# A change to a kernel

A Trainium2 kernel in raw Bass. Each change is traced through the code before it is run; then its result is given, and at the end why.

## The inputs

From the reference program:

~~~python
D_MODEL = 1024
BATCH = 1
SEQ = 256
DEPTH = 1
DEC_BATCH = 8
DEC_SEQ = 1
PAST_LEN = 2048
PAGE_SIZE = 128
POOL_WIDTH = 1024
POOL_WINDOWS = (2, 4, 8, 16)
POOL_GROUPS = len(POOL_WINDOWS)
POOL_GROUP_WIDTH = POOL_WIDTH // POOL_GROUPS
POOL_BUF = max(POOL_WINDOWS) - 1
RET_HEADS = 4
RET_QK_DIM = D_MODEL // RET_HEADS
RET_V_DIM = 2 * D_MODEL // RET_HEADS
RET_QK_WIDTH = RET_HEADS * RET_QK_DIM
RET_V_WIDTH = RET_HEADS * RET_V_DIM
RET_CHUNK = 128
ROPE_BASE = 10000.0
IN_SIZES = (POOL_WIDTH, RET_QK_WIDTH, RET_QK_WIDTH, RET_V_WIDTH, RET_V_WIDTH, D_MODEL, D_MODEL)
IN_WIDTH = sum(IN_SIZES)
IN_SPLITS = tuple(int(s) for s in np.cumsum(IN_SIZES)[:-1])
N_EXPERTS = 32
TOP_K = 4
D_EXPERT = D_MODEL
SWIGLU_LIMIT = 7.0
SWIGLU_ALPHA = 1.702
N_MOD = 6
EPS = 1e-6
kernel_name = "pool_retention_moe_adaln_decode_step"
_drawn_inputs = setup_inputs
def setup_inputs(seed: int = 0) -> dict:
    key = jax.random.key(seed)
    ks = jax.random.split(key, 24)
    f32 = jnp.float32
    D, E, F = D_MODEL, N_EXPERTS, D_EXPERT
    def nrm(k, shape, scale):
        return jax.random.normal(k, shape, f32) * scale
    return {
        "x_prompt": nrm(ks[0], (BATCH, SEQ, D), 1.0),
        "x_sample": nrm(ks[1], (DEC_BATCH, DEC_SEQ, D), 1.0),
        "c_prompt": nrm(ks[2], (BATCH, D), 1.0),
        "c_sample": nrm(ks[3], (DEC_BATCH, D), 1.0),
        "state_pool": nrm(ks[4], (DEPTH, DEC_BATCH, POOL_BUF, POOL_WIDTH), 1.0),
        "state_ret": nrm(ks[5], (DEPTH, DEC_BATCH, RET_HEADS, RET_QK_DIM, RET_V_DIM), 1.0),
        "w_ada": nrm(ks[6], (DEPTH, D, N_MOD * D), 0.5 * D ** -0.5),
        "b_ada": nrm(ks[7], (DEPTH, N_MOD * D), 0.02),
        "norm1_g": 1.0 + nrm(ks[8], (DEPTH, D), 0.1),
        "w_in": nrm(ks[9], (DEPTH, D, IN_WIDTH), D ** -0.5),
        "w_pool": nrm(ks[10], (DEPTH, POOL_GROUPS, POOL_GROUP_WIDTH, POOL_GROUP_WIDTH), POOL_GROUP_WIDTH ** -0.5),
        "pool_scale": 1.0 + nrm(ks[11], (DEPTH, POOL_WIDTH), 0.1),
        "w_up_pool": nrm(ks[12], (DEPTH, POOL_WIDTH, D), POOL_WIDTH ** -0.5),
        "w_up_ret": nrm(ks[13], (DEPTH, RET_V_WIDTH, D), RET_V_WIDTH ** -0.5),
        "w_out": nrm(ks[14], (DEPTH, D, D), D ** -0.5),
        "norm2_g": 1.0 + nrm(ks[15], (DEPTH, D), 0.1),
        "w_router": nrm(ks[16], (DEPTH, D, E), D ** -0.5),
        "b_router": nrm(ks[17], (DEPTH, E), 0.01),
        "w_expert_in": nrm(ks[18], (DEPTH, E, D, 2 * F), D ** -0.5),
        "b_expert_in": nrm(ks[19], (DEPTH, E, 2 * F), 0.01),
        "w_expert_out": nrm(ks[20], (DEPTH, E, F, D), F ** -0.5),
        "b_expert_out": nrm(ks[21], (DEPTH, E, D), 0.01),
        "final_norm_g": 1.0 + nrm(ks[22], (D,), 0.1),
    }
def setup_inputs(seed=0):
    import zlib
    import numpy as np
    out = dict(_drawn_inputs(seed))
    spreads = {}
    factors = {'pool_scale': 2.763, 'b_router': 7.716, 'b_expert_in': 29.991, 'b_expert_out': 36.611}
    for name, (base, spread) in spreads.items():
        noise = np.random.default_rng([zlib.crc32(name.encode()), seed]).standard_normal(out[name].shape)
        drawn = base * np.exp(spread * noise) if base else spread * noise
        out[name] = __import__('jax').numpy.asarray(drawn.astype(out[name].dtype))
    for name, factor in factors.items():
        out[name] = (out[name] * factor).astype(out[name].dtype)
    return out
~~~

## The kernel

This version passes the check below. Parts that the changes do not touch are left out, as marked.

~~~python
from contextlib import ExitStack
import numpy as np
import concourse.bass as bass
from concourse import mybir
F32 = mybir.dt.float32
F32R = mybir.dt.float32r
BF16 = mybir.dt.bfloat16
U32 = mybir.dt.uint32
I32 = mybir.dt.int32
ALU = mybir.AluOpType
ACT = mybir.ActivationFunctionType
AX = mybir.AxisListType.X
P = 128
D = 1024
KC = D // P
TP, TS = 256, 8
T = TP + TS
NB = 1 + TS
COL = 512
HEADS, QK, VD = 4, 256, 512
# ... lines 21 to 23 left out
WINDOWS = (2, 4, 8, 16)
BUF = 15
E = 32
TOPK = 4
LIMIT, ALPHA, EPS = 7.0, 1.702, 1e-6
# ... lines 29 to 40 left out
EARLY_STATES = 4
LATE_STATES = (6, 7, 4, 5)
V_TURNED = (4, 7, 5, 6)
RING = 3
# ... lines 45 to 48 left out
SLOTS = 32
SIDES = P // SLOTS
QUARTER = D // SIDES
OVERS = 8
ITEMS = E + T * TOPK // SLOTS
# ... lines 54 to 62 stand in the diff
CONST = {}
_at = 0
# ... lines 65 to 71 stand in the diff
EARLY_W = CONST["ones"][0] + P
def constant_table():
    t = np.zeros((P, CONST_W), np.float32)
    def put(name, a):
        a = np.asarray(a, np.float32).reshape(a.shape[0], -1)
        t[:a.shape[0], CONST[name][0]:CONST[name][0] + a.shape[1]] = a
    pos = np.concatenate([np.arange(TP), np.full(TS, PAST)]).astype(np.float32)
    inv = np.power(np.float32(10000.0), -np.arange(P, dtype=np.float32) / np.float32(P)).astype(np.float32)
    ang = (inv[:, None] * pos[None, :]).astype(np.float32)
    put("cos", np.cos(ang))
    put("sin", np.sin(ang))
    lg = np.log(1.0 - 2.0 ** (-5.0 - np.arange(HEADS)))
    j, i = np.arange(P)[:, None], np.arange(TP)[None, :]
    put("decay", np.stack([np.where(i >= j, np.exp(g * np.maximum(i - j, 0)), 0.0) for g in lg], 1))
    put("kdecay", np.stack([np.exp(g * (TP - 1 - (np.arange(P) + P * a))) for a in range(2) for g in lg], 1))
    put("ident", np.eye(P))
    put("upper", np.triu(np.ones((P, P)), 1))
    put("ones", np.ones((P, P)))
    put("sel", np.repeat((np.arange(96)[:, None] % GROUP == np.arange(TS)[None, :])[:, :, None], P, 2))
    put("eye8", np.tile(np.eye(TS).reshape(1, -1), (P, 1)))
    put("iota", np.tile(np.arange(P), (P, 1)))
    put("cntinv", np.tile(np.stack([1.0 / np.minimum(w, np.arange(TP) + 1) for w in WINDOWS]).reshape(1, -1), (P, 1)))
    put("selc", np.concatenate([np.eye(NB)[:, :1].repeat(TP, 1), np.eye(NB)[:, 1:]], 1))
    token = np.arange(P)[:, None] + P * np.arange(3)[None, :]
    put("iota3", np.where(token[:, :, None] < T, np.arange(E)[None, None, :], -1.0))
# ... lines 97 to 102 stand in the diff
def trunk_kernel(nc, x_prompt, x_sample, c_prompt, c_sample, state_pool, state_ret, w_ada, b_ada, norm1_g, w_in,
                 w_pool, pool_scale, w_up_pool, w_up_ret, w_out, norm2_g, w_router, b_router, w_expert_in,
                 b_expert_in, w_expert_out, b_expert_out, final_norm_g, consts,
                 y_prompt, y_sample, new_pool_prompt, new_ret_prompt, new_pool_sample, new_ret_sample):
# ... lines 107 to 109 left out
    with ctx:
        top = [(nc.sbuf_base + 63) // 64 * 64]
        def at(name, shape, offset, dt=F32):
            return nc.alloc_sbuf_tensor_at(name, shape, dt, offset=offset)
        def size(shape, dt=F32):
            return (int(np.prod(shape[1:])) * (2 if dt == BF16 else 4) + 31) // 32 * 32
# ... lines 116 to 121 left out
        xT = new("xT", [P, KC, T])
# ... lines 123 to 132 left out
        ring_at = top[0]
# ... lines 134 to 136 left out
        h_at = top[0]
# ... lines 138 to 176 left out
        moe_ring = list(ring) + [new(f"moe_ring{s}", [P, KC, COL]) for s in range(RING, CHUNKS)]
# ... lines 178 to 184 left out
        xg = new("xg", [P, QUARTER])
        xgT = new("xgT", [P, 2, SIDES * SLOTS])
# ... lines 187 to 189 left out
        act = new("act", [2 * SLOTS, COL])
        product = at("product", [P, 3, TOPK, E], top[0])
        glu_g = new("glu_g", [2 * SLOTS, COL])
        glu_l = new("glu_l", [2 * SLOTS, COL])
        glu_s = new("glu_s", [2 * SLOTS, COL])
        ostage = new("ostage", [SLOTS, D])
        assert top[0] <= h_at
        top[0] = h_at
# ... lines 198 to 203 stand in the diff
        assert top[0] <= v_at + 12544
        top[0] = v_at + 12544
        over_n = new("over_n", [E, OVERS])
# ... lines 207 to 216 left out
        gate_side = new("gate_side", [P, QUARTER])
        last_i = new("last_i", [P, 1], I32)
        gate_sample = new("gate_sample", [SIDES * TS, QUARTER])
# ... lines 220 to 223 left out
        sample_sum = new("sample_sum", [SIDES * TS, QUARTER])
        slot_f = new("slot_f", [P, 1])
        zero_h = new("zero_h", [P, COL], BF16)
# ... lines 227 to 232 left out
        g_final = new("g_final", [P, D])
# ... lines 234 to 252 left out
        small = new("small", [P, 16])
# ... lines 254 to 258 left out
        sh_q = new("sh_q", [P, QUARTER])
# ... lines 260 to 262 left out
        v_late = {h: at(f"v_late{h}", [P, 2, VD], ct_at + 4 * CONST[table][0]) for h, table in ((2, "sel"), (3, "cntinv"))}
        late_stage = at("late_stage", [P, len(LATE_STATES), VD], late_at)
        b_full = at("b_full", [96, 2 * D], v_at + 16384)
# ... lines 266 to 274 stand in the diff
            return ct[0:rows, a:a + w]
        ident = const("ident")
        ones = const("ones")
        def over(ap, n):
            return ap.unsqueeze(1).broadcast_to([ap.shape[0], n, ap.shape[1]])
# ... lines 280 to 288 stand in the diff
        samples_ready = sem("samples_ready")
        gate_taken = sem("gate_taken")
        split_prepared, values_split = sem("split_prepared"), sem("values_split")
        mix_in, v_loaded = sem("mix_in"), sem("v_loaded")
# ... lines 293 to 299 left out
        var_ready, std_ready = sem("var_ready"), sem("std_ready")
# ... lines 301 to 306 left out
        v_turned, v_copied = sem("v_turned"), sem("v_copied")
        rotated, mask_ready = sem("rotated"), sem("mask_ready")
        k_turned, k_copied = sem("k_turned"), sem("k_copied")
# ... lines 310 to 316 stand in the diff
        o_squared, o_added, o_summed = sem("o_squared"), sem("o_added"), sem("o_summed")
        o_normed = sem("o_normed")
        pooled_s = sem("pooled_s")
# ... lines 320 to 333 left out
        moe_loaded = [sem(f"moe_loaded{s}") for s in range(CHUNKS)]
        chunk_used = [sem(f"chunk_used{s}") for s in range(CHUNKS)]
# ... lines 336 to 340 left out
        paced = sem("paced")
        lin_ready = sem("lin_ready")
        last_rows_ready = sem("last_rows_ready")
        rows_in, gates_in = sem("rows_in"), sem("gates_in")
        sum_fed, combined = sem("sum_fed"), sem("combined")
        y_squared, y_ready, y_stored = sem("y_squared"), sem("y_ready"), sem("y_stored")
# ... lines 347 to 356 left out
        def spot(i):
            half = slice(4 * (i % 2), 4 * (i % 2) + 4)
# ... lines 359 to 369 left out
        def _(sp):
# ... lines 371 to 392 left out
            def up(dst, ready, src, c):
                sp.dma_start(dst, columns(src, c)).then_inc(ready, 16)
# ... lines 395 to 402 left out
            sp.dma_start(w_mix[:], w_pool[0].rearrange("g (c p) n -> p (g c) n", p=P)).then_inc(mix_in, 16)
# ... lines 404 to 408 left out
            sp.wait_ge(state_ready, EARLY_STATES)
# ... lines 410 to 434 left out
            def expert(e, j):
                if j < 4:
                    src = w_expert_in[0, e, 2 * P * j:2 * P * (j + 1)].rearrange("(p a) n -> p (a n)", a=2)
                else:
                    src = w_expert_out[0, e, COL * (j - 4):COL * (j - 3)].rearrange("(p a) n -> p (a n)", a=4)
                sp.dma_start(moe_ring[j][:].rearrange("p k n -> p (k n)"), src).then_inc(moe_loaded[j], 16)
# ... lines 441 to 448 left out
            expert(0, 0)
            sp.wait_ge(out_ready, KC)
            expert(0, 4)
# ... lines 452 to 469 stand in the diff
        def _(pe):
            def turn(out, in_):
                return nc.tensor.transpose(out, in_, ident[0:in_.shape[0], 0:in_.shape[0]])
# ... lines 473 to 478 left out
            for k in range(KC):
                if k >= 4:
                    pe.wait_ge(x_copied, k - 3)
                for t, (t0, n) in enumerate(TILES):
                    mm = turn(ps[:, k % 4, t0:t0 + n], xtok[0:n, t, k * P:(k + 1) * P])
# ... lines 484 to 536 left out
            def values_turned(first, end):
                for g in range(first, end):
                    c4, t = g // 3, g % 3
                    t0, n = TILES[t]
# ... lines 541 to 565 left out
            def retained(h, half):
# ... lines 567 to 572 left out
                for c in (2 * half, 2 * half + 1):
# ... lines 574 to 576 left out
                    cols = slice(h * VD + c * P, h * VD + (c + 1) * P)
# ... lines 578 to 589 left out
            def spread(n):
                b, h = n // HEADS, n % HEADS
                if n == 0:
                    pe.wait_ge(state_taken, EARLY_STATES)
# ... lines 594 to 610 left out
            def mixed(n):
                g, c = n // 2, n % 2
                if n == 0:
                    pe.wait_ge(mix_in, 16)
# ... lines 615 to 782 left out
            def late_state(n, bank, t):
                h, half = n // 2, n % 2
# ... lines 785 to 799 left out
            pe.wait_ge(state_taken, EARLY_STATES + 1)
# ... lines 801 to 814 left out
            def sums_begun():
                for g in range(SIDES):
                    nc.tensor.matmul(ps[:, ACC + g, :], zero_h[:, 0:P], zero_h[:], start=True, stop=False)
                    for t in range(2):
                        for k in range(2):
                            nc.tensor.matmul(ps[:, ACC + g, t * QUARTER + k * P:t * QUARTER + (k + 1) * P], xT[:, 2 * g + k, t * P:(t + 1) * P], ident, start=False, stop=False)
            def rows_added(t):
                pe.wait_ge(sum_fed, FED_ROWS[t])
                for g in range(SIDES):
                    nc.tensor.matmul(ps[:, ACC + g, t * QUARTER:(t + 1) * QUARTER], ident, y_in[t][:, g * QUARTER:(g + 1) * QUARTER], start=False, stop=False)
            def combine(i):
                pe.wait_ge(sum_fed, FED_OUT[i])
                for t in range(2):
                    for g in range(SIDES):
                        slots = slice(SLOTS * g, SLOTS * (g + 1))
# ... lines 830 to 839 stand in the diff
                    if first and t < 2:
                        pe.wait_ge(rows_ready, 2 * t + 2)
                    elif first:
                        pe.wait_ge(last_rows_ready, 2)
                    for g in range(SIDES):
                        mm = nc.tensor.matmul(side(1, g)[:, 0:QUARTER], picked[0:n, t, 0:SLOTS], rows[0:n, t, g * QUARTER:(g + 1) * QUARTER],
                                              start=(t == 0), stop=(t == 2))
                mm.then_inc(xg_ready, 1)
            def pick(q, e):
                pe.wait_ge(picked_ready, 3 * q + 3)
                for t in range(3):
                    values = slot_v[:, t, 0, :] if e is None else slot_v[:, t, bass.ds(e, 1), :].rearrange("p a b -> p (a b)")
                    mm = nc.tensor.matmul(ps[:, 1, QUARTER:QUARTER + 2], picked[:, t, :], values, start=(t == 0), stop=(t == 2))
# ... lines 853 to 860 left out
            def biases(q):
                pe.wait_ge(bias_sel_ready, q + 1)
                pe.wait_ge(hidden_taken, 2 * q + 2)
                for g in range(SIDES):
                    nc.tensor.matmul(side(0, g), bias_sel[:], bsplit[:, g * COL:(g + 1) * COL], start=True, stop=False)
            def hidden(j, e):
                pe.wait_ge(moe_loaded[j], e * 16 + 16)
                w = moe_ring[j][:].rearrange("p k n -> p (k n)").rearrange("p (a n) -> p a n", a=2)
                for a in range(2):
                    for g in range(SIDES):
                        mm = nc.tensor.matmul(side(0, g), xgT[:, a, j * SLOTS:(j + 1) * SLOTS], w[:, a, g * COL:(g + 1) * COL],
                                              start=False, stop=(j == 3 and a == 1))
                mm.then_inc(chunk_used[j], 1)
            def turn_hidden(q):
                pe.wait_ge(act_ready, q + 1)
                pe.sem_inc(paced, 1)
# ... lines 877 to 883 stand in the diff
                    nc.tensor.matmul(side(2, g)[:, 0:QUARTER], bias_out[:], bsplit_out[:, g * QUARTER:(g + 1) * QUARTER], start=True, stop=False)
                pe.wait_ge(act_taken, q + 1)
                for h in range(2):
# ... lines 887 to 892 stand in the diff
                    mm.then_inc(chunk_used[4 + h], 1)
            late_state(4, 3, 1).then_inc(state_ready, 1)
            pe.wait_ge(state_taken, EARLY_STATES + 2)
# ... lines 896 to 898 left out
            pe.wait_ge(state_taken, EARLY_STATES + 3)
# ... lines 900 to 940 left out
            last = pe.value_load(item_i[0:1, bass.ds(prev + 1, 1)], min_val=0, max_val=E - 1)
# ... lines 942 to 944 left out
            hidden(0, last)
            turn_hidden(prev)
            hidden(1, last)
            pe.wait_ge(sum_fed, FED_SAMPLES[0])
            outward(prev, before)
            hidden(2, last)
# ... lines 951 to 971 stand in the diff
                act_e.dma_start(dst, src).then_inc(ready, 16)
            load(ct[:, 0:EARLY_W], consts[:, 0:EARLY_W], const_in)
            load(rows72[0:48], b_ada[0].rearrange("(a p) -> a p", p=P), vec_in)
# ... lines 975 to 980 left out
            for k in range(KC):
                act_e.wait_ge(x_turned, k + 1)
                nc.scalar.copy(xT[:, k, :], ps[:, k % 4, 0:T]).then_inc(x_copied, 1)
            def squares(base):
                for k in range(KC):
                    if k >= 2:
                        act_e.wait_ge(sq_summed, base + k - 1)
                    nc.scalar.activation(sq[:, k % 2, :], xT[:, k, :], ACT.Square).then_inc(sq_ready, 1)
                act_e.wait_ge(var_ready, 1)
                nc.scalar.activation(rstd[:], rstd[:], ACT.Sqrt).then_inc(std_ready, 1)
# ... lines 991 to 1003 left out
            def take_keys():
                act_e.wait_ge(late_const, 16)
                act_e.wait_ge(rotated, 2)
                for g in range(4):
                    t, hp = g // 2, g % 2
                    act_e.wait_ge(k_turned, g + 1)
                    for h in (2 * hp, 2 * hp + 1):
                        kept = kdec_late[h][:, t, :] if h == HEADS - 1 else kdec[:, t, h * QK:(h + 1) * QK]
                        nc.scalar.activation(kept, ps[:, V_TURNED[g], (h % 2) * QK:(h % 2 + 1) * QK], ACT.Copy,
                                             scale=const("kdecay")[:, t * HEADS + h:t * HEADS + h + 1]).then_inc(k_copied, 1)
# ... lines 1014 to 1040 left out
            def square_heads(first):
                act_e.wait_ge(so_copied, 1)
                for h in (first, first + 1):
                    if h >= 2:
                        act_e.wait_ge(o_summed, h - 1)
                    nc.scalar.activation(o_sq[h % 2][:], projT[:, V0 + 4 * h:V0 + 4 * h + 4, :], ACT.Square).then_inc(o_squared, 1)
# ... lines 1047 to 1085 left out
            act_e.wait_ge(var_ready, 2)
            nc.scalar.activation(o_rs[:], o_rs[:], ACT.Sqrt).then_inc(std_ready, 1)
            act_e.wait_ge(bias_split, 1)
            for k in range(KC):
# ... lines 1090 to 1092 left out
                nc.scalar.activation(xs[:, k, 0:TP], xT[:, k, 0:TP], ACT.Copy, scale=scale2[:, k, 0:1]).then_inc(xs_ready, 1)
                if k < KC - 1:
                    nc.scalar.activation(sq[:, k % 2, :], xT[:, k, :], ACT.Square).then_inc(sq_ready, 1)
            act_e.wait_ge(var_ready, 3)
            nc.scalar.activation(rstd3[:], rstd3[:], ACT.Sqrt).then_inc(std_ready, 1)
            act_e.wait_ge(rstd3_ready, 1)
            for t in range(2):
                for h in range(2):
                    nc.scalar.activation(rows[:, t, h * COL:(h + 1) * COL], ps[:, 2 * t + h, :], ACT.Copy, scale=rstd3[:, t:t + 1]).then_inc(rows_ready, 1)
            def take_late(i, bank):
                act_e.wait_ge(state_ready, EARLY_STATES + i + 1)
                nc.scalar.copy(late_stage[:, i, :], ps[:, bank, :]).then_inc(state_taken, 1)
# ... lines 1105 to 1112 left out
            def squash(q, last=False):
                act_e.wait_ge(chunk_used[3], q + 1)
                nc.scalar.copy(lin[:], ps[2 * SLOTS:P, 0, :]).then_inc(lin_ready, 1)
                act_e.wait_ge(lin_ready, q + 1)
                act_e.sem_inc(hidden_taken, 1)
# ... lines 1118 to 1124 left out
            def take_outward(q):
                act_e.wait_ge(chunk_used[5], q + 1)
# ... lines 1127 to 1134 left out
            act_e.sem_inc(eo_taken, 1)
            def take_scaled(q):
                act_e.wait_ge(chunk_used[5], q + 1)
                act_e.wait_ge(slots_taken, SLOT_STEPS * q + SLOT_STEPS)
                nc.scalar.activation(out_rows[:], ps[:, 2, 0:QUARTER], ACT.Copy, scale=slots_w[:, bass.ds(q, 1)]).then_inc(eo_taken, 1)
# ... lines 1140 to 1149 left out
            squash(prev)
            take_hidden(prev)
            take_scaled(prev)
            squash(prev + 1, True)
# ... lines 1154 to 1173 stand in the diff
            def step(ins):
                done[0] += 1
                ins.then_inc(dve_step, 1)
                dve.wait_ge(dve_step, done[0])
            tt, ts, stt, cp = nc.vector.tensor_tensor, nc.vector.tensor_scalar, nc.vector.scalar_tensor_tensor, nc.vector.tensor_copy
            step(nc.vector.memset(cT[:], 0.0))
            dve.wait_ge(c_turned, 1)
            cp(cT[:, :, 0:NB], ps[:, 7, 0:KC * NB].rearrange("p (k n) -> p k n", n=NB)).then_inc(c_copied, 1)
            dve.wait_ge(vec_turned, 1)
            cp(vecT[:], ps[:, 6, 0:72]).then_inc(vec_copied, 1)
            def norm(h, base):
                dve.wait_ge(sq_summed, base + KC)
                ts(rstd[:], ps[:, 6, 0:T], 1.0 / D, EPS, ALU.mult, ALU.add).then_inc(var_ready, 1)
                dve.wait_ge(std_ready, 1)
                step(nc.vector.reciprocal(rstd[:], rstd[:]))
                step(tt(h[:], xT[:], over(rstd[:], KC), ALU.mult))
# ... lines 1190 to 1195 left out
            def stage_rows(b, ready):
                dve.wait_ge(ada_ready, ready)
                if b == 0:
                    cp(mod_stage[b][:], ps[:, 4 + b, :]).then_inc(ada_staged, 1)
# ... lines 1200 to 1202 left out
            def take_columns(b):
# ... lines 1204 to 1206 left out
                if b == 0:
                    tt(mod, turned, vecT[:, 0:16].rearrange("p (g j) -> p g j", j=4).unsqueeze(3).broadcast_to([P, 4, 4, NB]), ALU.add).then_inc(mod_ready, 1)
                else:
                    cp(mod, turned).then_inc(mod_ready, 1)
# ... lines 1211 to 1213 left out
            stt(scale1[:], modT[:, 8:16, :], 1.0, each(vecT[:, 48:56], NB), ALU.add, ALU.mult).then_inc(normed, 1)
            dve.wait_ge(normed, 1)
            modulate_samples(hT, scale1, 0)
            def take_block(p, j):
                dve.wait_ge(in_ready, 4 * p + j + 1)
                cp(projT[:, 4 * IN_ORDER[p] + j, :], ps[:, j, 0:T]).then_inc(odd_taken, 1)
            def rotate(first, scale):
# ... lines 1221 to 1223 left out
                stt(rot_a[:], x2, scale, sin, ALU.mult, ALU.mult).then_inc(dve_step, 1)
                stt(rot_b[:], x1, scale, sin, ALU.mult, ALU.mult).then_inc(dve_step, 1)
                done[0] += 2
                dve.wait_ge(dve_step, done[0])
                stt(x1, x1, scale, cos, ALU.mult, ALU.mult).then_inc(dve_step, 1)
                stt(x2, x2, scale, cos, ALU.mult, ALU.mult).then_inc(dve_step, 1)
# ... lines 1230 to 1235 left out
                dve.sem_inc(rotated, 1)
# ... lines 1237 to 1250 left out
            tt(q_mask[:],
               projT[:, Q0:Q0 + KC, TP:T].unsqueeze(3).broadcast_to([P, KC, TS, TS]),
               const("eye8").rearrange("p (a b) -> p a b", b=TS).unsqueeze(1).broadcast_to([P, KC, TS, TS]), ALU.mult).then_inc(mask_ready, 1)
# ... lines 1254 to 1258 left out
            dve.sem_inc(pooled_s, 1)
# ... lines 1260 to 1269 left out
            for g in range(2):
                dve.wait_ge(tail_turned, g + 1)
                cp(u_rows[:, g * COL:(g + 1) * COL], ps[0:BUF + TS, 5 + g, :]).then_inc(tail_copied, 1)
# ... lines 1273 to 1281 left out
            def take_state(n):
                dve.wait_ge(state_ready, n + 1)
                if n >= 2:
                    dve.wait_ge(state_stored[n % 2], 16 * (n // 2))
                cp(s_stage[:, n % 2, :], ps[:, 4, :]).then_inc(state_taken, 1)
# ... lines 1287 to 1294 left out
            def split_low(i):
                rest, cols = vtok[0:TS, 2, i * D:(i + 1) * D], slice(i * D, (i + 1) * D)
# ... lines 1297 to 1299 left out
                dve.sem_inc(values_split, 1)
# ... lines 1301 to 1314 left out
            for n in range(TS * HEADS):
# ... lines 1316 to 1320 left out
                stt(at_h, at_h, GAMMA[h], outer[:, n % 2], ALU.mult, ALU.add).then_inc(s_updated, 1)
            for par in range(2):
                dve.wait_ge(state_stored[par], 16 * EARLY_STATES // 2)
            dve.wait_ge(so_done, TS)
            for h in range(HEADS):
                cp(o_rows[:, h * VD:(h + 1) * VD], ps[GROUP * h:GROUP * h + TS, 7, :]).then_inc(so_rows, 1)
            dve.wait_ge(so_turned, 1)
            cp(projT[:, V0:V0 + 16, TP:T], ps[:, 6, 0:16 * TS].rearrange("p (c t) -> p c t", t=TS)).then_inc(so_copied, 1)
# ... lines 1329 to 1333 left out
            ts(o_rs[:], ps[:, 4:8, 0:T], 1.0 / VD, EPS, ALU.mult, ALU.add).then_inc(var_ready, 1)
# ... lines 1335 to 1345 left out
            dve.wait_ge(std_ready, 2)
# ... lines 1347 to 1353 left out
            dve.sem_inc(o_normed, 1)
            take_pool_branch(4, KC)
            dve.wait_ge(up_taken, KC)
            for n in range(KC):
# ... lines 1358 to 1360 left out
                dve.sem_inc(up_taken, 1)
# ... lines 1362 to 1364 left out
                elif n == 2:
# ... lines 1366 to 1374 left out
                    dve.sem_inc(rb_taken, 1)
            dve.wait_ge(bias_split, 1)
            for n in range(KC):
# ... lines 1378 to 1382 left out
                tt(xT[:, n, TP:T], xT[:, n, TP:T], up_a[:, 0:TS], ALU.add).then_inc(x1_ready, 1)
# ... lines 1384 to 1387 left out
                tt(xs[:, n, TP:T], xT[:, n, TP:T], scale2[:, n, 1:NB], ALU.mult).then_inc(xs_sample, 1)
            dve.wait_ge(xs_used, KC)
            cp(lt[:, 0:T], ps[0:2 * E, 6, 0:T]).then_inc(lt_ready, 1)
            dve.wait_ge(lt_turned, 1)
            turned = ps[:, 5, 0:6 * E].rearrange("p (t e) -> p t e", t=3)
            ts(rstd3[:], turned[:, :, E], 1.0 / D, EPS, ALU.mult, ALU.add).then_inc(var_ready, 1)
            dve.wait_ge(std_ready, 3)
            step(nc.vector.reciprocal(rstd3[:], rstd3[:]))
            dve.sem_inc(rstd3_ready, 1)
# ... lines 1397 to 1401 left out
            dve.sem_inc(exp_in, 1)
# ... lines 1403 to 1415 left out
            dve.sem_inc(hidden_taken, 2)
            for t in range(3):
                ts(picked[:, t, :], const("slot"), rankm[:, t, 0:1], None, ALU.is_equal).then_inc(picked_ready, 1)
            for h in range(2):
                cols = slice(h * COL, (h + 1) * COL)
                stt(rows[0:TS, 2, cols], ps[0:TS, (7, 4)[h], :], rstd3[0:TS, 2:3], sh_sample[:, cols], ALU.mult, ALU.add).then_inc(last_rows_ready, 1)
# ... lines 1422 to 1425 left out
            dve.sem_inc(items_summed, 1)
            dve.wait_ge(xg_ready, 1)
            tt(xg[:], ps[:, 1, 0:QUARTER], sh_q[:], ALU.add).then_inc(xg_taken, 1)
# ... lines 1429 to 1434 left out
            dve.sem_inc(dues_ready, 1)
# ... lines 1436 to 1449 left out
            dve.sem_inc(routes_ready, 1)
            prev = dve.value_load(last_i[0:1, 0:1], min_val=E - 2, max_val=ITEMS - 2)
            def choose(q, e):
                for t in range(3):
                    ts(picked[:, t, :], const("slot"), item_base[:, bass.ds(q, 1)], rankm[:, t, bass.ds(e, 1)], ALU.add, ALU.is_equal).then_inc(picked_ready, 1)
            def take_slots(q, at_q):
                dve.wait_ge(slots_ready, q + 1)
                ts(slots_u[:, at_q], ps[:, 1, QUARTER:QUARTER + 1], const("skip"), None, ALU.add).then_inc(slots_taken, 1)
                cp(slots_w[:, at_q], ps[:, 1, QUARTER + 1:QUARTER + 2]).then_inc(slots_taken, 1)
            def take_gathered(q):
                dve.wait_ge(xg_ready, q + 1)
                tt(xg[:], ps[:, 1, 0:QUARTER], sh_q[:], ALU.add).then_inc(xg_taken, 1)
            def make_act(q):
                dve.wait_ge(chunk_used[3], q + 1)
                ts(glu_g[:], ps[0:2 * SLOTS, 0, :], LIMIT, None, ALU.min).then_inc(glu_ready, 1)
                dve.wait_ge(lin_ready, q + 1)
                ts(glu_l[:], lin[:], LIMIT, -LIMIT, ALU.min, ALU.max).then_inc(glu_step, 1)
                dve.wait_ge(glu_ready, q + 1)
                dve.sem_inc(hidden_taken, 1)
                dve.wait_ge(glu_step, 2 * q + 1)
                stt(glu_l[:], glu_l[:], 1.0, glu_g[:], ALU.add, ALU.mult).then_inc(glu_step, 1)
# ... lines 1471 to 1481 left out
            def spread_slots(q):
                step(cp(slot_f[:], slots_u[:, bass.ds(q, 1)]))
                for g in range(SIDES):
                    side = slice(SLOTS * g, SLOTS * (g + 1))
                    ts(slot_samples[side, TS * g:TS * (g + 1)], const("iota")[side, 0:TS], float(TP), slot_f[side], ALU.add, ALU.is_equal)
                ts(slot_rows[:, 0:P], const("iota"), slot_f[:], None, ALU.is_equal)
                ts(slot_rows[:, P:TP], const("iota"), float(P), slot_f[:], ALU.add, ALU.is_equal).then_inc(sum_fed, 1)
            def gate_outward(q):
                dve.wait_ge(eo_taken, q + 2)
                tt(gated[:], out_rows[:], gate_side[:], ALU.mult).then_inc(sum_fed, 1)
            def add_samples(i):
                dve.wait_ge(combined, SUM_SAMPLES[i])
                step(tt(sample_sum[:], sample_sum[:], ps[0:SIDES * TS, 2, QUARTER:2 * QUARTER], ALU.add))
            last = dve.value_load(item_i[0:1, bass.ds(prev + 1, 1)], min_val=0, max_val=E - 1)
            dve.wait_ge(slots_ready, prev + 1)
            choose(prev + 1, last)
            step(nc.vector.memset(slot_samples[:], 0.0))
            step(nc.vector.memset(sample_sum[:], 0.0))
# ... lines 1500 to 1506 stand in the diff
            add_samples(0)
            dve.sem_inc(sum_fed, 1)
            spread_slots(prev)
            dve.wait_ge(late_in, 32)
            dve.wait_ge(rows_in, 16 * 2)
            for t in range(2):
# ... lines 1513 to 1540 stand in the diff
            def step(ins):
                done[0] += 1
                ins.then_inc(pool_step, 1)
                pool.wait_ge(pool_step, done[0])
            tt, ts, cp = nc.gpsimd.tensor_tensor, nc.gpsimd.tensor_scalar, nc.gpsimd.tensor_copy
            pool.wait_ge(h_ready, KC)
            pool.dma_start(ct[:, EARLY_W:CONST_W], consts[:, EARLY_W:CONST_W]).then_inc(late_const, 16)
            for g in range(8):
                pool.dma_start(b_rows[g // 4][GROUP * (g % 4):GROUP * (g % 4 + 1)],
                               b_ada[:, 2 * D + g * COL:2 * D + (g + 1) * COL].broadcast_to([GROUP, COL])).then_inc(rows_biased, 16)
# ... lines 1551 to 1566 left out
            pool.sem_inc(pool_done, 1)
            cp(sel_split[:], const("sel", 96)).then_inc(split_prepared, 1)
# ... lines 1569 to 1573 left out
            for g in range(4):
                kind, half = g // 2, g % 2
                pool.dma_start(kept_rows[kind, :, half * COL:(half + 1) * COL], mod_stage[1 + kind][GROUP * (2 + half):GROUP * (2 + half) + NB]).then_inc(rows_kept, 16)
# ... lines 1577 to 1579 left out
            for n in range(EARLY_STATES):
                pool.wait_ge(state_taken, n + 1)
                pool.dma_start(new_ret_prompt[0, 0, n // 2, (n % 2) * P:(n % 2 + 1) * P], s_stage[:, n % 2, :]).then_inc(state_stored[n % 2], 16)
            pool.wait_ge(score_taken, 2 * HEADS)
            cp(kdec_late[2][:], kdec[:, :, 2 * QK:3 * QK]).then_inc(split_prepared, 1)
# ... lines 1585 to 1590 left out
            pool.dma_start(sh_first[:], kept_rows[0, 0:1].broadcast_to([TS, D])).then_inc(rows_back, 16)
            for g in range(SIDES):
                pool.dma_start(sh_q[SLOTS * g:SLOTS * (g + 1)], kept_rows[0, 0:1, g * QUARTER:(g + 1) * QUARTER].broadcast_to([SLOTS, QUARTER])).then_inc(rows_back, 16)
# ... lines 1594 to 1601 left out
            pool.dma_start(rbias[:], b_router.broadcast_to([P, E])).then_inc(route_in, 16)
            pool.wait_ge(bias_in, 96)
            for full, dst in ((b_full[:, 0:D], bsplit[:, 0:D]), (b_full[:, D:2 * D], bsplit[:, D:2 * D]), (b_full_out[:], bsplit_out[:])):
                high = b_half[:]
                step(cp(high, full))
                step(cp(dst[0:32], high[0:32]))
                step(tt(b_part[:], full, high, ALU.subtract))
                step(cp(high, b_part[:]))
                step(cp(dst[32:64], high[32:64]))
                step(tt(full, b_part[:], high, ALU.subtract))
                step(cp(dst[64:96], full[64:96]))
            pool.sem_inc(bias_split, 1)
            step(nc.gpsimd.memset(b_full[:, 0:11 * P], 0.0))
            for i in range(2):
                pool.dma_start(moe_rows.rearrange("t n -> (t n)").rearrange("(p i n) -> p i n", p=96, i=2)[:, i, :], b_full[:, 0:11 * P]).then_inc(moe_cleared, 16)
            pool.wait_ge(moe_cleared, 32)
# ... lines 1618 to 1624 stand in the diff
            first = const("eye96", 96)[:, 0:1].broadcast_to([96, SLOTS])
            cp(bias_sel[:], first).then_inc(bias_sel_ready, 1)
            cp(bias_out[:], first).then_inc(out_bias_ready, 1)
            store_late(1)
            store_late(2)
            def bias_column(dst, e, ready):
                column = const("eye96", 96)[:, bass.ds(e, 1)]
                cp(dst[:], column.broadcast_to([96, SLOTS])).then_inc(ready, 1)
            pool.wait_ge(routes_ready, 1)
            second = pool.value_load(item_i[0:1, 1:2], min_val=0, max_val=E - 1)
            pool.wait_ge(chunk_used[0], 1)
# ... lines 1636 to 1648 stand in the diff
                pool.sem_inc(paced, 1)
                cp(slot_u[:], slots_u[:, bass.ds(q, 1)]).then_inc(slot_u_ready, 1)
                bias_column(bias_out, here, out_bias_ready)
                pool.wait_ge(slot_u_ready, q + 1)
                pool.sem_inc(paced, 1)
# ... lines 1654 to 1657 left out
                pool.sem_inc(rows_free, 1)
            with pool.Fori(1, prev) as q:
                here = pool.value_load(item_i[0:1, bass.ds(q, 1)], min_val=0, max_val=E - 1)
                after = pool.value_load(item_i[0:1, bass.ds(q + 1, 1)], min_val=0, max_val=E - 1)
                pool.wait_ge(chunk_used[0], q + 1)
                pool.sem_inc(paced, 1)
# ... lines 1664 to 1668 left out
            last = pool.value_load(item_i[0:1, bass.ds(prev + 1, 1)], min_val=0, max_val=E - 1)
            pool.wait_ge(chunk_used[0], prev + 1)
            pool.sem_inc(paced, 1)
            bias_column(bias_sel, last, bias_sel_ready)
# ... lines 1673 to 1679 stand in the diff
            pool.sem_inc(paced, 1)
            bias_column(bias_out, last, out_bias_ready)
_INS = ["x_prompt", "x_sample", "c_prompt", "c_sample", "state_pool", "state_ret", "w_ada", "b_ada", "norm1_g", "w_in",
        "w_pool", "pool_scale", "w_up_pool", "w_up_ret", "w_out", "norm2_g", "w_router", "b_router", "w_expert_in",
        "b_expert_in", "w_expert_out", "b_expert_out", "final_norm_g"]
# ... lines 1685 to 1701 left out
~~~

## The check

Each version is built for the chip and then run in the instruction-level simulator with its race detector on. The run must end, and the outputs must be finite and agree with the reference within bounds. A version can fail by a data race, a semaphore race, a deadlock, NaN or inf, wrong values, a read of memory that it has not written, or a refusal by the build. The simulator fills memory that was never written with NaN and refuses most reads of bytes that still belong to an earlier tile. The race detector takes semaphore waits and drains, with what follows from them, as order. Queue order serves between TensorE's matmuls and transposes, except in the row-tile case below; on another engine it does not order a compute instruction's write after an earlier compute instruction's read, whatever the distance. It also counts as data races, when nothing orders them, two engines on one PSUM bank and 32-partition quadrant, reads included; two matmuls from different row tiles of one tiling mode into one bank and quadrant; and two Pool instructions in which different Q7 cores both read or both write the same 16 partitions, the cores being counted from each operand's start partition. A wait on an engine's compute instruction covers its earlier compute instructions. Most reads of SBUF or PSUM bytes last written under another tensor's name are refused, padding included.

## Change 1, to the kernel above

~~~diff
--- before.py
+++ after.py
@@ -54,9 +54,9 @@
 SLOT_STEPS = 2
 DUES, BASES = 264, 384
 ACC = 4
-FED_OUT, FED_SAMPLES, FED_ROWS, FED_ALL = (2, 7, 10), (3, 8), (5, 6), 11
+FED_OUT, FED_SAMPLES, FED_ROWS, FED_SQUARES = (2, 7, 10), (3, 8), (5, 6), 11
 BEGIN_AT = 24
-SUM_ROWS, SUM_SAMPLES, SUM_ALL = 5, (2, 4, 6), 7
+SUM_RESIDUAL, SUM_ROWS, SUM_SAMPLES, SUM_SQUARES = 3, 6, (2, 5, 7), 8
 CHUNKS = 6
 GAMMA = [float(np.exp(np.log(np.float32(1) - np.float32(2) ** np.float32(-5 - h)))) for h in range(HEADS)]
 TILES = [(0, P), (P, P), (TP, TS)]
@@ -65,7 +65,7 @@
 for _name, _w in [("ident", P), ("iota", P), ("selc", T), ("iota3", 3 * E), ("slotval", 3), ("over", 8), ("eye96", 36),
                   ("ones", P), ("upper", P), ("align", 1), ("cos", T), ("sin", T), ("decay", HEADS * TP), ("kdecay", 2 * HEADS),
                   ("sel", TS * P), ("eye8", TS * TS), ("cntinv", 4 * TP),
-                  ("slot", P), ("skip", 1)]:
+                  ("slot", P), ("fold", SIDES * TS), ("skip", 1)]:
     CONST[_name] = (_at, _w)
     _at += _w
 CONST_W = _at
@@ -97,6 +97,7 @@
     put("slotval", token - SKIP)
     put("over", np.tile(SLOTS * np.arange(1, OVERS + 1), (P, 1)))
     put("slot", np.tile(np.arange(P) % SLOTS, (P, 1)))
+    put("fold", np.tile(np.eye(TS), (SIDES, SIDES)))
     put("skip", np.full((P, 1), SKIP))
     put("eye96", np.tile(np.eye(E), (3, 1)))
     return t
@@ -198,6 +199,8 @@
         sh_first = new("sh_first", [TS, D])
         sh_sample = new("sh_sample", [TS, D])
         lin = at("lin", [2 * SLOTS, COL], h_at)
+        g_sample = at("g_sample", [SIDES * TS, QUARTER], h_at + 2048)
+        sample_x = at("sample_x", [P, SIDES * (2 * SIDES + 1) * TS], h_at + 4096)
         assert top[0] <= v_at
         rows_at = top[0] = v_at
         rows = new("rows", [P, 3, D])
@@ -266,9 +269,13 @@
         b_full_out = at("b_full_out", [96, D], work + (G0 + 16) * T * 4)
         b_part = at("b_part", [96, D], work + G0 * T * 4)
         b_half = at("b_half", [96, D], work + G0 * T * 4 + size([96, D]), BF16)
-        y_out = [at(f"y_out{t}", [P, D], ring_at + 4096 * t) for t in range(3)]
+        y_out = [at(f"y_out{t}", [P, D], ring_at + 4096 * t) for t in range(2)]
+        sample_out = at("sample_out", [SIDES * TS, QUARTER], ring_at + 8192)
+        sample_part = at("sample_part", [SIDES * TS, QUARTER], ring_at + 24576)
+        sample_y = at("sample_y", [SIDES * TS, QUARTER], ring_at + 25600)
+        sample_sq = at("sample_sq", [SIDES * TS, QUARTER], ring_at + 26624)
         y_in = [at(f"y_in{t}", [P, D], ct_at + 4 * CONST["cos"][0] + 4096 * t) for t in range(2)]
-        y_sq = [at(f"y_sq{t}", [P, D], ring_at + 12288 + 4096 * t) for t in range(3)]
+        y_sq = [at(f"y_sq{t}", [P, D], ring_at + 12288 + 4096 * t) for t in range(2)]
         ps = ctx.enter_context(nc.psum_tensor("ps", [P, 8, 512], F32))
         def const(name, rows=P):
             a, w = CONST[name]
@@ -280,9 +287,9 @@
         def each(ap, n):
             return ap.unsqueeze(2).broadcast_to([ap.shape[0], ap.shape[1], n])
         def summed(t):
-            return ps[:, ACC:ACC + SIDES, t * QUARTER:(t + 1) * QUARTER] if t < 2 else ps[0:TS, 0:2, :]
-        def cut_rows(ap, t):
-            return ap.rearrange("p (b n) -> p b n", b=SIDES if t < 2 else 2)
+            return ps[:, ACC:ACC + SIDES, t * QUARTER:(t + 1) * QUARTER]
+        def cut_rows(ap):
+            return ap.rearrange("p (b n) -> p b n", b=SIDES)
         def sem(name):
             return ctx.enter_context(nc.semaphore(name))
         const_in, late_const, x_in, c_in, vec_in, spool_in = sem("const_in"), sem("late_const"), sem("x_in"), sem("c_in"), sem("vec_in"), sem("spool_in")
@@ -310,7 +317,7 @@
         scored, score_taken = sem("scored"), sem("score_taken")
         o_ready, o_taken = sem("o_ready"), sem("o_taken")
         state_ready, state_taken, state_stored = sem("state_ready"), sem("state_taken"), [sem("state_stored0"), sem("state_stored1")]
-        late_stored = sem("late_stored")
+        sample_x_ready = sem("sample_x_ready")
         v_spread, outer_ready, s_updated = sem("v_spread"), sem("outer_ready"), sem("s_updated")
         so_done = sem("so_done")
         so_rows, so_turned, so_copied = sem("so_rows"), sem("so_turned"), sem("so_copied")
@@ -452,18 +459,24 @@
             sp.wait_ge(dues_ready, 1)
             for e in range(1, E):
                 due = sp.value_load(cum_i[0:1, e - 1:e], min_val=1, max_val=ITEMS)
-                for j in range(CHUNKS):
+                for j in range(CHUNKS - 1 if e == E - 1 else CHUNKS):
                     sp.wait_ge(chunk_used[j], due)
                     expert(e, j)
-            for t, (t0, n) in enumerate(TILES):
+            sp.wait_ge(chunk_used[5], due)
+            for half in range(2):
+                part = slice(half * 4 * COL, (half + 1) * 4 * COL)
+                src = w_expert_out[0, E - 1, COL:2 * COL].rearrange("(p a) n -> p (a n)", a=4)
+                sp.dma_start(moe_ring[5][:].rearrange("p k n -> p (k n)")[:, part], src[:, part]).then_inc(moe_loaded[5] if half == 0 else mix_in, 16)
+            for t, (t0, n) in enumerate(TILES[0:2]):
                 sp.wait_ge(y_ready, t + 1)
-                dst = y_prompt[0, t0:t0 + n] if t < 2 else y_sample[:, 0]
-                sp.dma_start(dst, y_out[t][0:n]).then_inc(y_stored, 16)
-            sp.wait_ge(y_stored, 48)
+                sp.dma_start(y_prompt[0, t0:t0 + n], y_out[t][:]).then_inc(y_stored, 16)
+            sp.wait_ge(y_ready, 3)
+            for g in range(SIDES):
+                sp.dma_start(y_sample[:, 0, g * QUARTER:(g + 1) * QUARTER], sample_out[TS * g:TS * (g + 1)]).then_inc(y_stored, 16)
+            sp.wait_ge(y_stored, 16 * (2 + SIDES))
             sp.wait_ge(tail_stored, 48)
-            for par in range(2):
-                sp.wait_ge(state_stored[par], 16 * EARLY_STATES // 2)
-            sp.wait_ge(late_stored, 16 * len(LATE_STATES))
+            sp.wait_ge(state_stored[0], 16 * (EARLY_STATES // 2 + len(LATE_STATES)))
+            sp.wait_ge(state_stored[1], 16 * EARLY_STATES // 2)
             for i in range(SPOTS):
                 sp.wait_ge(st_stored[i], 16 * 2 * TS // SPOTS)
         @block.tensor
@@ -830,10 +843,12 @@
                         mm = nc.tensor.matmul(ps[:, ACC + g, t * QUARTER:(t + 1) * QUARTER], slot_rows[slots, t * P:(t + 1) * P], gated[slots], start=False, stop=(i == 2 and t == 1))
                 mm.then_inc(combined, 1)
                 nc.tensor.matmul(ps[0:SIDES * TS, 2, QUARTER:2 * QUARTER], slot_samples[:], out_rows[:], start=True, stop=True).then_inc(combined, 1)
-            def residual(h):
-                nc.tensor.matmul(ps[0:TS, h, :], zero_h[:, 0:TS], zero_h[:], start=True, stop=False)
-                for k in range(4 * h, 4 * h + 4):
-                    nc.tensor.matmul(ps[0:TS, h, (k % 4) * P:(k % 4 + 1) * P], xT[:, k, TP:T], ident, start=False, stop=False)
+            def residual():
+                pe.wait_ge(sample_x_ready, 1)
+                nc.tensor.matmul(ps[0:SIDES * TS, 1, 0:QUARTER], zero_h[:, 0:SIDES * TS], zero_h[:, 0:QUARTER], start=True, stop=False)
+                for k in range(KC):
+                    mm = nc.tensor.matmul(ps[0:SIDES * TS, 1, (k % 2) * P:(k % 2 + 1) * P], sample_x[:, k * SIDES * TS:(k + 1) * SIDES * TS], ident, start=False, stop=(k == KC - 1))
+                mm.then_inc(combined, 1)
             def gather(q, first=False):
                 pe.wait_ge(picked_ready, 3 * q + 3)
                 for t, (t0, n) in enumerate(TILES):
@@ -877,7 +892,7 @@
                 for a in range(4):
                     mm = turn(ps[:, 3, 2 * P + 2 * SLOTS * a:2 * P + 2 * SLOTS * (a + 1)], act[:].rearrange("s (p a) -> s a p", a=4)[:, a, :])
                 mm.then_inc(act_turned, 1)
-            def outward(q, e):
+            def outward(q, e, in_parts=False):
                 pe.wait_ge(out_bias_ready, q + 1)
                 pe.wait_ge(eo_taken, q + 1)
                 for g in range(SIDES):
@@ -887,6 +902,8 @@
                     pe.wait_ge(moe_loaded[4 + h], e * 16 + 16)
                     w = moe_ring[4 + h][:].rearrange("p k n -> p (k n)").rearrange("p (a n) -> p a n", a=4)
                     for a in range(4):
+                        if in_parts and h == 1 and a == 2:
+                            pe.wait_ge(mix_in, 32)
                         for g in range(SIDES):
                             mm = nc.tensor.matmul(side(2, g)[:, 0:QUARTER], actT[:, a, h * SLOTS:(h + 1) * SLOTS], w[:, a, g * QUARTER:(g + 1) * QUARTER],
                                                   start=False, stop=(h == 1 and a == 3))
@@ -951,21 +968,18 @@
             rows_added(0)
             pe.wait_ge(slots_taken, SLOT_STEPS * prev + 2 * SLOT_STEPS)
             pe.sem_inc(paced, 1)
-            residual(1)
+            residual()
             hidden(3, last)
             combine(1)
             rows_added(1)
             turn_hidden(prev + 1)
             pe.wait_ge(sum_fed, FED_SAMPLES[1])
-            outward(prev + 1, last)
+            outward(prev + 1, last, True)
             combine(2)
             pe.wait_ge(hidden_taken, 2 * prev + 6)
             pe.sem_inc(paced, 1)
-            residual(0)
-            pe.wait_ge(sum_fed, FED_ALL)
-            for g in range(SIDES):
-                mm = nc.tensor.matmul(ps[0:TS, g // 2, (g % 2) * QUARTER:(g % 2 + 1) * QUARTER], ident[0:SIDES * TS, TS * g:TS * (g + 1)], sample_sum[:], start=False, stop=(g % 2 == 1))
-            mm.then_inc(combined, 1)
+            pe.wait_ge(y_squared, 3)
+            nc.tensor.matmul(ps[0:SIDES * TS, 0, 0:1], const("fold", SIDES * TS), small[0:SIDES * TS, 4:5], start=True, stop=True).then_inc(combined, 1)
         @block.scalar
         def _(act_e):
             def load(dst, src, ready):
@@ -1154,20 +1168,22 @@
             take_hidden(prev + 1)
             take_scaled(prev + 1)
             def square_rows(t):
-                n = TILES[t][1]
-                act_e.wait_ge(combined, SUM_ROWS if t < 2 else SUM_ALL)
-                nc.scalar.activation(cut_rows(y_sq[t][0:n], t), summed(t), ACT.Square, accum_out=small[0:n, 2 + t:3 + t]).then_inc(y_squared, 1)
-            def take_root(t):
+                act_e.wait_ge(combined, SUM_ROWS)
+                nc.scalar.activation(cut_rows(y_sq[t][:]), summed(t), ACT.Square, accum_out=small[:, 2 + t:3 + t]).then_inc(y_squared, 1)
+            def square_samples():
+                act_e.wait_ge(sum_fed, FED_SQUARES)
+                nc.scalar.activation(sample_sq[:], sample_y[:], ACT.Square, accum_out=small[0:SIDES * TS, 4:5]).then_inc(y_squared, 1)
+            def take_root(t, n=P):
                 act_e.wait_ge(var_ready, 4 + t)
-                nc.scalar.activation(small[:, 5 + t:6 + t], small[:, 5 + t:6 + t], ACT.Sqrt).then_inc(std_ready, 1)
+                nc.scalar.activation(small[0:n, 5 + t:6 + t], small[0:n, 5 + t:6 + t], ACT.Sqrt).then_inc(std_ready, 1)
             act_e.wait_ge(std_ready, 3)
             nc.scalar.activation(rstd3[:], rstd3[:], ACT.Sqrt).then_inc(std_ready, 1)
             square_rows(0)
             square_rows(1)
             take_root(0)
+            square_samples()
             take_root(1)
-            square_rows(2)
-            take_root(2)
+            take_root(2, SIDES * TS)
         @block.vector
         def _(dve):
             done = [0]
@@ -1500,7 +1516,7 @@
             step(nc.vector.memset(small[:, 2:5], 0.0))
             spread_slots(prev - 1)
             take_gathered(prev + 1)
-            dve.wait_ge(gates_in, 16 * 2 * SIDES)
+            dve.wait_ge(gates_in, 16 * 3 * SIDES)
             gate_outward(prev - 1)
             make_act(prev)
             take_slots(prev + 1, bass.ds(prev + 1, 1))
@@ -1513,28 +1529,35 @@
                 tt(y_in[t][:], y_in[t][:], gate_all[:], ALU.mult).then_inc(sum_fed, 1)
             gate_outward(prev)
             make_act(prev + 1)
-            dve.wait_ge(gates_in, 16 * 3 * SIDES)
+            dve.wait_ge(gates_in, 16 * 4 * SIDES)
             step(tt(sample_sum[:], sample_sum[:], sample_rows[:], ALU.add))
             add_samples(1)
             dve.sem_inc(sum_fed, 1)
             spread_slots(prev + 1)
+            step(tt(sample_sum[:], sample_sum[:], gate_sample[:], ALU.mult))
+            dve.wait_ge(combined, SUM_RESIDUAL)
+            step(tt(sample_sum[:], sample_sum[:], ps[0:SIDES * TS, 1, 0:QUARTER], ALU.add))
             gate_outward(prev + 1)
             def variance(t):
                 dve.wait_ge(y_squared, t + 1)
                 ts(small[:, 5 + t:6 + t], small[:, 2 + t:3 + t], 1.0 / D, EPS, ALU.mult, ALU.add).then_inc(var_ready, 1)
+            def inverse_root(t, n=P):
+                dve.wait_ge(std_ready, 5 + t)
+                step(nc.vector.reciprocal(small[0:n, 5 + t:6 + t], small[0:n, 5 + t:6 + t]))
             def finish_rows(t):
-                n = TILES[t][1]
-                dve.wait_ge(std_ready, 5 + t)
-                step(nc.vector.reciprocal(small[:, 5 + t:6 + t], small[:, 5 + t:6 + t]))
-                stt(cut_rows(y_out[t][0:n], t), summed(t), small[0:n, 5 + t:6 + t], cut_rows(g_final[0:n], t), ALU.mult, ALU.mult).then_inc(y_ready, 1)
-            add_samples(2)
-            tt(sample_sum[:], sample_sum[:], gate_sample[:], ALU.mult).then_inc(sum_fed, 1)
+                inverse_root(t)
+                stt(cut_rows(y_out[t][:]), summed(t), small[:, 5 + t:6 + t], cut_rows(g_final[:]), ALU.mult, ALU.mult).then_inc(y_ready, 1)
+            dve.wait_ge(combined, SUM_SAMPLES[2])
+            step(tt(sample_part[:], ps[0:SIDES * TS, 2, QUARTER:2 * QUARTER], gate_sample[:], ALU.mult))
+            tt(sample_y[:], sample_part[:], sample_sum[:], ALU.add).then_inc(sum_fed, 1)
             variance(0)
             variance(1)
             finish_rows(0)
-            variance(2)
+            dve.wait_ge(combined, SUM_SQUARES)
+            ts(small[0:SIDES * TS, 7:8], ps[0:SIDES * TS, 0, 0:1], 1.0 / D, EPS, ALU.mult, ALU.add).then_inc(var_ready, 1)
             finish_rows(1)
-            finish_rows(2)
+            inverse_root(2, SIDES * TS)
+            stt(sample_out[:], sample_y[:], small[0:SIDES * TS, 7:8], g_sample[:], ALU.mult, ALU.mult).then_inc(y_ready, 1)
         @block.gpsimd
         def _(pool):
             done = [0]
@@ -1618,7 +1641,7 @@
             def store_late(i):
                 n = LATE_STATES[i]
                 pool.wait_ge(state_taken, EARLY_STATES + i + 1)
-                pool.dma_start(new_ret_prompt[0, 0, n // 2, (n % 2) * P:(n % 2 + 1) * P], late_stage[:, i, :]).then_inc(late_stored, 16)
+                pool.dma_start(new_ret_prompt[0, 0, n // 2, (n % 2) * P:(n % 2 + 1) * P], late_stage[:, i, :]).then_inc(state_stored[0], 16)
             pool.sem_inc(rows_free, 1)
             store_late(0)
             pool.wait_ge(mask_sum, 1)
@@ -1636,13 +1659,17 @@
             pool.sem_inc(paced, 1)
             bias_column(bias_sel, second, bias_sel_ready)
             store_late(3)
-            pool.wait_ge(late_stored, 16 * len(LATE_STATES))
+            pool.wait_ge(state_stored[0], 16 * (EARLY_STATES // 2 + len(LATE_STATES)))
             pool.dma_start(g_final[:], final_norm_g.unsqueeze(0).broadcast_to([P, D])).then_inc(late_in, 16)
             pool.dma_start(gate_all[:], kept_rows[1, 0:1].broadcast_to([P, D])).then_inc(late_in, 16)
             for g in range(SIDES):
                 cols = slice(g * QUARTER, (g + 1) * QUARTER)
                 pool.dma_start(gate_side[SLOTS * g:SLOTS * (g + 1)], kept_rows[1, 0:1, cols].broadcast_to([SLOTS, QUARTER])).then_inc(gates_in, 16)
                 pool.dma_start(gate_sample[TS * g:TS * (g + 1)], kept_rows[1, 1:NB, cols]).then_inc(gates_in, 16)
+                pool.dma_start(g_sample[TS * g:TS * (g + 1)], final_norm_g[cols].unsqueeze(0).broadcast_to([TS, QUARTER])).then_inc(gates_in, 16)
+            step(nc.gpsimd.memset(sample_x[:], 0.0))
+            spread_x = sample_x[:].rearrange("p (g r) -> p g r", g=SIDES)[:, :, 0:2 * SIDES * TS].rearrange("p g (b c) -> p g b c", b=2)[:, :, :, 0:TS]
+            cp(spread_x, xT[:, :, TP:T].rearrange("p (g b) s -> p g b s", b=2)).then_inc(sample_x_ready, 1)
             prev = pool.value_load(last_i[0:1, 0:1], min_val=E - 2, max_val=ITEMS - 2)
             def scatter(q, here):
                 pool.wait_ge(eo_taken, q + 2)
@@ -1673,7 +1700,7 @@
             pool.wait_ge(eo_taken, prev + 1)
             pool.sem_inc(paced, 1)
             bias_column(bias_out, before, out_bias_ready)
-            pool.wait_ge(gates_in, 16 * 2 * SIDES)
+            pool.wait_ge(gates_in, 16 * 3 * SIDES)
             for g in range(SIDES):
                 pool.dma_start(sample_rows[TS * g:TS * (g + 1)], moe_rows[TP:T, g * QUARTER:(g + 1) * QUARTER]).then_inc(gates_in, 16)
             pool.wait_ge(eo_taken, prev + 2)
~~~

### Trace

1. Hunks in order.
- Constants: `FED_SQUARES` is 11. Sums: `SUM_RESIDUAL` 3, `SUM_ROWS` 6, `SUM_SAMPLES` (2,5,7), `SUM_SQUARES` 8.
- Table: `fold`, 32 columns between `slot` and `skip`, filled with tiled `eye(8)`.
- SBUF: `g_sample` at h_at+2048, `sample_x` at h_at+4096. In the ring: `sample_out` +8192, `sample_part` +24576, `sample_y` +25600, `sample_sq` +26624.
- `summed` and `cut_rows` lose the sample case.
- Semaphores: `late_stored` becomes `state_stored[0]`; `sample_x_ready` is new.
- SP: the last expert's chunk 5 comes in two halves, on `moe_loaded[5]` and `mix_in`; the sample store becomes four DMAs.
- PE: `residual()` on bank 1, `outward(..., in_parts)`, a `fold` matmul on bank 0.
- ACT: `square_samples`, a shorter `take_root(2)`.
- DVE: new sample tail; `gates_in` counts 3 and 4 per side.
- Pool: `g_sample` loads, `sample_x` built, late stores counted on `state_stored[0]`.

2. Does the `sum_fed` count still fit? DVE: spread 1, gate 2, inc 3, spread 4, rows 5 and 6, gate 7, inc 8, spread 9, gate 10, `sample_y` 11. This matches (2,7,10), (3,8), (5,6), 11. `combined`: combine(0) gives 1 and 2, `residual()` 3, combine(1) 4 and 5, combine(2) 6 and 7, fold 8. All five constants fit. The call of combine(0) is in lines left out, but `FED_SAMPLES[0]` before `outward(prev, before)` needs `add_samples(0)`, which needs `combined` at 2, so it precedes `residual()`.

3. Merged `state_stored[0]`. Early stores n=0 and n=2 bring 32, four late stores 64, so 16*(2+4)=96 is the full total for Pool and SP. Can a late store meet DVE's `wait_ge(state_stored[par], 16 * EARLY_STATES // 2)`? Late stores wait for `state_taken` 5, from ACT's `take_late`, which waits for PE's `late_state`. PE gets there after DVE's later `so_rows` and routing work. Only early increments can meet the 32.

4. Reused `mix_in`. The first 16 is `w_mix`; `mixed(0)` waits for it on PE. The second increment is issued after SP's `wait_ge(chunk_used[5], due)`, raised by PE much later. PE waits for 32, the total. Closed.

5. `sample_x`: [128, 4*9*8=288]. `spread_x` puts xT chunk k=2g+b, sample s at 72g+32b+s. Block k starts at 64g+32b, so the column in the block is 8g+s. Last write: 216+32+7=255, and the last block ends at 256. Output row 8g+s, columns (k%2)*128, matches `gate_sample`'s layout. The memset is waited for by `step`, and PE waits for `sample_x_ready`.

6. What do the new aliases at h_at cover? `sh_first` takes h_at to +4096 and `sh_sample` +4096 to +8192. `lin` ends at +2048, `g_sample` at +3072, `sample_x` at +5248. The printed read of `sh_sample` is DVE's `last_rows_ready` instruction, before `routes_ready`, which Pool waits for. No printed later reader exists. Both new tensors are wholly written under their own names.

7. Bank 1 in `residual()`: PE waits for `slots_taken` at 2*(prev+2). DVE runs `take_gathered(prev+1)` before `take_slots(prev+1)`, so both readers of bank 1 are done. The zero matmul opens the 32 rows and 256 columns; the eight others add. DVE reads after `combined` 3, and no printed later PE write targets bank 1.

8. Ring aliases: `sample_part`, `sample_y` and `sample_sq` lie in ring slot 1 (16384 to 32768), beyond `y_sq1`, which ends at 20480. The writers follow `combined` 7, after `hidden(1, last)` on PE. Nothing overlaps.

9. The tail: ACT does squares 0 and 1, root 0 (var 4), sample squares (sum_fed 11), root 1, root 2. DVE does sample_y (11), var 4, var 5, finish 0 (std 5), then waits for `combined` 8. PE's fold waits for `y_squared` 3, which ACT reaches after var 4. There is no cycle. `std_ready` reaches 4 by the spare Sqrt, then 5, 6, 7. The fold matmul on bank 0 follows `hidden_taken` 2*prev+6 = 2+2*(prev+2), so bank 0 is drained. Rows 8g+s sum over g through `fold`, giving the full square per sample. The PSUM page of the Trainium skill forbids two PSUM inputs in one Vector instruction; every new one has at most one.

10. DVE reads banks 4 to 7 in `finish_rows(0)`. Could that meet ACT's `square_rows(1)`? `variance(1)` first waits for `y_squared` 2, so no.

11. Value order: (partial sums * gate) + residual, then the last part * gate. This equals the old sum. `gates_in`: 12 DMAs give 192, and Pool waits for 192 before adding four more to 256. Both waits are full totals.

12. The split chunk. The halves are 2048 floats each, so `a` 0 and 1 lie in half 0, `a` 2 and 3 in half 1. `outward(prev + 1, last, True)` waits for `mix_in` 32 at a == 2. Who else may read this chunk? The ring is loaded once per expert, after `cum_i[0:1, e - 1:e]` items, so items are in expert order, and an expert with more than 32 tokens has several items. If expert 31 has two, `before` is 31 and `outward(prev, before)` waits only for `moe_loaded[5]` at 31*16+16=512, which half 0 alone satisfies. It then reads `a` 2 and 3 with no wait for `mix_in`. Issue order does not help: half 1 is issued after half 0, so the completion of half 0 says nothing about half 1. That would be a data race.

13. Does the given input reach it? Tokens per expert average 264*4/32=33 against 32 slots, so several experts overflow, and `prev` is data dependent. Shared shifts and router biases spread the loads, pulling the median slightly below the mean. Whether expert 31 has more than 32 tokens cannot be settled from the printed lines. With at most 32, `before` is 30: its waits concern an older fill, and step 12's reader never meets the split load.

14. Weighing: all else closes. The one fault found depends on the load of expert 31, somewhat more likely than not to be at most 32. The riskiest access is the split `moe_ring[5]` read; with one item for expert 31, `pe.wait_ge(mix_in, 32)` closes it. Otherwise a data race would come first. The forecast leans to a pass, with the race as the main alternative.

Verdict before the run: it passes the check (chance of passing: 60 in 100).

### Result

The version passed the check. It also gave the right result on a Trainium2 chip.

## Why change 1 passed

A near version failed with a semaphore race:

~~~text
SemaphoreRace: PE (I-3588) waits for semaphore $219 moe_loaded5 >= 512, which can be met by SP (I-980) (incremented it to 512) and also by SP (I-981) (incremented it to 528): on hardware the wait may pass after either.
~~~

From that version to this one:

~~~diff
--- before.py
+++ after.py
@@ -467,5 +467,5 @@
                 part = slice(half * 4 * COL, (half + 1) * 4 * COL)
                 src = w_expert_out[0, E - 1, COL:2 * COL].rearrange("(p a) n -> p (a n)", a=4)
-                sp.dma_start(moe_ring[5][:].rearrange("p k n -> p (k n)")[:, part], src[:, part]).then_inc(moe_loaded[5], 16)
+                sp.dma_start(moe_ring[5][:].rearrange("p k n -> p (k n)")[:, part], src[:, part]).then_inc(moe_loaded[5] if half == 0 else mix_in, 16)
             for t, (t0, n) in enumerate(TILES[0:2]):
                 sp.wait_ge(y_ready, t + 1)
@@ -904,5 +904,5 @@
                     for a in range(4):
                         if in_parts and h == 1 and a == 2:
-                            pe.wait_ge(moe_loaded[5], 16 * E + 16)
+                            pe.wait_ge(mix_in, 32)
                         for g in range(SIDES):
                             mm = nc.tensor.matmul(side(2, g)[:, 0:QUARTER], actT[:, a, h * SLOTS:(h + 1) * SLOTS], w[:, a, g * QUARTER:(g + 1) * QUARTER],
@@ -978,4 +978,5 @@
             combine(2)
             pe.wait_ge(hidden_taken, 2 * prev + 6)
+            pe.sem_inc(paced, 1)
             pe.wait_ge(y_squared, 3)
             nc.tensor.matmul(ps[0:SIDES * TS, 0, 0:1], const("fold", SIDES * TS), small[0:SIDES * TS, 4:5], start=True, stop=True).then_inc(combined, 1)
~~~

The easiest place to break was the split of expert 31's chunk 5 into two DMAs issued with no wait between them. PE waits `pe.wait_ge(moe_loaded[4 + h], e * 16 + 16)`, which for e = 31 is 512. In the near version both halves raised `moe_loaded[5]`, taking it from 496 to 512 and 528. A wait for 512 could then be met by either SP increment, as the message says of I-980 and I-981. The repair also adds `pe.sem_inc(paced, 1)` before the wait for `y_squared`, a line the message does not concern. The rule is the message's; the Trainium skill's DMA page gives the chip reason: a DMA's engines finish independently, so with two DMAs in flight on one semaphore the second's early increments can fill the first's count.

Here `moe_loaded[5] if half == 0 else mix_in` leaves 512 as the total of `moe_loaded[5]`, so only half 0 meets it. Half 1 takes `mix_in` from 16 to 32, and `pe.wait_ge(mix_in, 32)` stands before a = 2, where that half begins. The reuse is clean because half 1 is issued after `sp.wait_ge(chunk_used[5], due)`, long after the first `mix_in` load was waited for at 16 (likely; the call of `mixed` is left out).

The trace in hindsight. Steps 4 and 14 decided it, resting on `mix_in` reaching 32 and the wait before a = 2; the trace never spelled out why the halves may not share `moe_loaded[5]`.

Step 3's order of PE after `so_rows`, and step 13's estimate of expert 31's load, rested on left-out lines and a guess. The run raised no race over the late stores' shared `state_stored[0]`.

Step 12's fault still stands in the passing version's code: were expert 31 to have two items, `outward(prev, before)` would have no printed wait for half 1. The result shows only that this run met no such race; no run on other inputs is shown.

To carry over. When one DMA load is split into two in flight together, check that each half raises its own semaphore, or that every wait asks for the full total, and that each reader of the second half waits for it.
